# A change to a kernel

A Trainium2 kernel in raw Bass. Each change is traced through the code before it is run; then its result is given, and at the end why.

## The inputs

From the reference program:

~~~python
D_MODEL = 1024
BATCH = 1
SEQ = 256
DEPTH = 1
CHUNK = 64
N_META = 16
BLOCK = math.gcd(N_META, CHUNK)
N_MIXERS = 2
N_LAYERS_A = (DEPTH + N_MIXERS - 1) // N_MIXERS
N_LAYERS_B = DEPTH // N_MIXERS
EPS = 1e-6
D_FF = 2816
A_HEADS = 8
A_DK = D_MODEL // 2 // A_HEADS
A_DV = D_MODEL // A_HEADS
A_CONV = 4
A_QK = A_HEADS * A_DK
A_V = A_HEADS * A_DV
A_COLS = 2 * A_QK + 2 * A_V + 2 * A_HEADS
B_HEADS = 8
B_DK = 128
B_DV = D_MODEL // B_HEADS
B_F = B_HEADS * B_DK
B_I = B_HEADS * B_DV
B_COLS = 2 * B_F + 2 * B_I
DEPTH_2 = 2
HEAD_DIM = 64
N_ATT_HEADS = 8
ATT_WIDTH = N_ATT_HEADS * HEAD_DIM
N_CONV_GROUPS = 8
CONV_WIDTH = 512
MIX_WIDTH = ATT_WIDTH + CONV_WIDTH
IN_COLS = 4 * ATT_WIDTH + 4 * CONV_WIDTH
CONV_K = 3
DILATED_CONFIGS = ((128, 1), (512, 4), (2048, 16))
NUM_BUCKETS = 32
MAX_DISTANCE = 1024
Q_BLOCK = 128
_drawn_inputs = setup_inputs
def setup_inputs(seed=0):
    out = dict(first_inputs(seed))
    for name, value in second_inputs(seed + 1).items():
        if name != "x":
            out[name + "_2"] = value
    return out
def setup_inputs(seed=0):
    import zlib
    import numpy as np
    out = dict(_drawn_inputs(seed))
    spreads = {}
    factors = {'a_conv_b': 3.932, 'rel_bias_2': 3.425, 'post_norm_g_2': 4.11}
    for name, (base, spread) in spreads.items():
        noise = np.random.default_rng([zlib.crc32(name.encode()), seed]).standard_normal(out[name].shape)
        drawn = base * np.exp(spread * noise) if base else spread * noise
        out[name] = __import__('jax').numpy.asarray(drawn.astype(out[name].dtype))
    for name, factor in factors.items():
        out[name] = (out[name] * factor).astype(out[name].dtype)
    return out
~~~

## The kernel

This version passes the check below. Parts that the changes do not touch are left out, as marked.

~~~python
from contextlib import ExitStack
from functools import partial
import numpy as np
import concourse.bass as bass
from concourse import mybir
F32 = mybir.dt.float32
F32R = mybir.dt.float32r
ALU = mybir.AluOpType
ACT = mybir.ActivationFunctionType
AX_X = mybir.AxisListType.X
P = 128
D = 1024
KT = D // P
S = 256
NMETA = 16
T = S + NMETA
DFF = 2816
NF = DFF // P
NH = 8
EPS = 1e-6
NEG = -1.0e30
CH = 1024
NB_FFN = 2 * NF + NF
NB_A = 25 + 8
NB_L = 40
NCHUNK = 2 * NB_FFN + NB_A + 2 * NB_L
NADA = 48
V_NG = 0
V_CW = V_NG + 48
V_CB = V_CW + 32
V_BADA = V_CB + 8
V_PRE = V_BADA + 48
V_POST = V_PRE + 16
V_CW2 = V_POST + 16
V_C = V_CW2 + 24
V_GB = V_C + 8
NVEC = V_GB + 2
C_ID = 0
C_ONE = C_ID + 128
C_MASK = C_ONE + 128
C_E3 = C_MASK + 272
C_FOLD = C_E3 + 8
NCONST = C_FOLD + 128
def bucket_of(rel):
    n = np.abs(rel)
    nf = np.maximum(n, 1).astype(np.float32)
    large = 8 + (np.log(nf / np.float32(8)) / np.float32(np.log(1024 / 8)) * np.float32(8)).astype(np.int32)
    large = np.minimum(large, 15)
    return np.where(rel > 0, 16, 0) + np.where(n < 8, n, large)
def shape_constants():
# ... lines 51 to 57 left out
    c[:, C_FOLD:C_FOLD + 128] = np.tile(np.eye(32), (4, 4))
    rel = np.arange(-255, 256)
    mult = (np.abs(rel) <= 64).astype(np.float64) + (rel % 4 == 0) + (rel % 16 == 0)
# ... lines 61 to 64 left out
class Eng:
    def __init__(self, sem):
        self.sem, self.n, self.ops, self.seen = sem, 0, [], {}
    def wait(self, *marks):
        for m in marks:
            if m is not None and self.seen.get(id(m[0]), 0) < m[1]:
                self.seen[id(m[0])] = m[1]
                self.ops.append((None, m))
    def __call__(self, fn, *after):
        self.wait(*after)
        self.n += 1
        self.ops.append((fn, (self.sem, 1)))
        return (self.sem, self.n)
    def quiet(self, fn, *after):
        self.wait(*after)
        self.ops.append((fn, None))
    def dma(self, fn, mark, *after):
        self.wait(*after)
        self.ops.append((fn, (mark[0], 16)))
        return mark
    def replay(self, eng):
        for fn, m in self.ops:
            if fn is None:
                eng.wait_ge(m[0], m[1])
            elif m is None:
                fn()
            else:
                fn().then_inc(m[0], m[1])
def build(nc, xT, wst, wada, vec, cst, tab, rb, outT):
    ctx = ExitStack()
    with ctx:
        def sb(name, shape, dt=F32, c=ctx):
            return c.enter_context(nc.sbuf_tensor(name, shape, dt))
        def sem(name):
            return ctx.enter_context(nc.semaphore(name))
        NRAW, NW, NADR = 5, 5, 3
        raw = sb("raw", [P, NRAW, CH])
        w1 = sb("w1", [P, NW, CH], F32R)
        w2 = sb("w2", [P, NW, CH], F32R)
        hT = sb("hT", [P, KT, T])
        u1 = sb("u1", [P, KT, T], F32R)
        u2 = sb("u2", [P, KT, T], F32R)
        yg = sb("yg", [P, KT, T])
# ... lines 108 to 116 left out
        tmp = sb("tmp", [P, 4, T])
# ... lines 118 to 130 left out
        ps = ctx.enter_context(nc.psum_tensor("ps", [P, 8, 512], F32))
# ... lines 132 to 141 left out
        drt = nc.dram_tensor("bias_rows", [NH, 512], F32)
        m_x = []
        def load_x(q):
            m_x.extend(2 * [sp.dma(partial(nc.sync.dma_start, hT[:, 2 * q:2 * q + 2, :], xT[:, 2 * q:2 * q + 2, :]),
                                   (s_x[q], 16))])
        st = {"load": 0, "split": 0, "use": 0}
        used, split, freed, upper = {}, {}, {}, {}
        landed = {}
        def load():
            c = st["load"]
            st["load"] += 1
            m = (s_raw[c % NRAW], 16 * (c // NRAW + 1))
            landed[c] = sp.dma(partial(nc.sync.dma_start, raw[:, c % NRAW, :], wst[c]), m, freed.get(c - NRAW))
        def advance(upto):
            while st["split"] <= min(upto, NCHUNK - 1):
                c = st["split"]
                st["split"] += 1
                while st["load"] < min(c + NRAW, NCHUNK):
                    load()
                r, a, b = raw[:, c % NRAW, :], w1[:, c % NW, :], w2[:, c % NW, :]
                m = upper[c] = act(partial(nc.scalar.copy, a, r), landed[c], used.get(c - NW))
                split[c] = freed[c] = dve(partial(nc.vector.tensor_tensor, b, r, a.bitcast(F32), ALU.subtract),
                                          m, landed[c], used.get(c - NW))
        def chunk(ahead=NW - 1):
            c = st["use"]
            st["use"] += 1
            if ahead:
                advance(c + ahead)
            pe.wait(split[c])
            return c
        def done_chunk(c, mark):
            used[c] = mark
        free = {b: None for b in range(8)}
        rot = [0]
        def take():
            b = rot[0] % 4
            rot[0] += 1
            return b
        def tile_products(out, c, kt, x1, x2, first, last, mark):
            o = (kt % 8) * P
            a, b = w1[:, c % NW, o:o + P], w2[:, c % NW, o:o + P]
            pe.quiet(partial(nc.tensor.matmul, out, a, x1, start=first, stop=False))
            pe.quiet(partial(nc.tensor.matmul, out, a, x2, start=False, stop=False))
            f = partial(nc.tensor.matmul, out, b, x1, start=False, stop=last)
            return pe(f) if mark else pe.quiet(f)
        HB = 3
        ready = []
        def head(x1, x2, n, high, low, order=range(KT), hook=None, nb=HB):
            c_ = [chunk(0 if i else NW - 1) for i in range(nb)]
            b_ = [take() for _ in range(nb)]
            pe.wait(*[free[b] for b in b_])
            if high is um1:
                dense(6)
            order = list(order)
            for i, kt in enumerate(order[:KT - 1]):
# ... lines 197 to 200 left out
                for b, c in zip(b_, c_):
                    for w in (w1, w2):
                        pe.quiet(partial(nc.tensor.matmul, ps[:, b, 0:n], w[:, c % NW, o:o + P], x1[:, kt, :],
                                         start=i == 0 and w is w1, stop=False))
                pe.wait(low[kt])
                for b, c in zip(b_, c_):
# ... lines 207 to 212 left out
            for b, c in zip(b_, c_):
                m = tile_products(ps[:, b, 0:n], c, kt, x1[:, kt, :], x2[:, kt, :], False, True, True)
                done_chunk(c, m)
                ready.append((b, m))
        def block(x1, x2, n, mid=None, at=KT - 2, ahead=NW - 1):
            if ready:
# ... lines 219 to 222 left out
            for kt in range(KT):
                if mid and kt == at:
                    mid()
                m = tile_products(ps[:, b, 0:n], c, kt, x1[:, kt, :], x2[:, kt, :], kt == 0, kt == KT - 1,
# ... lines 227 to 229 left out
        def row_of_tiles(n_out, n_k, x1, x2, n, evac, after, paired=True):
# ... lines 231 to 237 left out
            for j in range(n_out):
                b = take()
                pe.wait(free[b])
                for kt in range(n_k):
                    if j == n_out - 1 and n == T and kt in (8, 12, 16):
                        first_boundary_sums(kt // 4 - 2)
                    elif j == n_out - 1 and n == S and kt == n_k // 2:
                        early_sums(n, paired)
                    pe.wait(after[kt] if j == 0 else None)
# ... lines 247 to 253 left out
                evac(j, b, m)
        ad = {"load": 0, "use": 0}
        sb_acc, sb_adr = {}, []
        ada_used, ada_land, acc_m = {}, {}, {}
        def ada_load():
            k = ad["load"]
            ad["load"] += 1
            adr = sb_adr[k // 24]
            ada_land[k] = sp.dma(partial(nc.sync.dma_start, adr[:, k % NADR, :], wada[k]),
                                 (s_ada[k % NADR], 16 * (k // NADR + 1)), ada_used.get(k - NADR))
        def ada_step(acc, guard=None):
            k = ad["use"]
            ad["use"] += 1
            kt, third = (k % 24) // 3, k % 3
            a, w, c = acc[:, 1024 * third:1024 * third + 1024], sb_adr[k // 24][:, k % NADR, :], cact[:, kt:kt + 1]
# ... lines 269 to 276 left out
        def ada_fold(third, acc, tr):
            a = slice(1024 * third, 1024 * third + 1024)
            m = dve(partial(nc.vector.transpose, tr[:, a], acc[:, a]), acc_m[third])
            part_m[third] = dve(partial(nc.vector.tensor_reduce, part[:, 32 * third:32 * third + 32],
                                        tr[:, a].rearrange("p (c f) -> p c f", f=32), AX_X, ALU.add),
                                m, part_m.get("used"))
        def ada_sums(l):
            pe.wait(free[4], m_fold, *[part_m[t] for t in range(3)])
            m = pe(partial(nc.tensor.matmul, ps[:, 4, 256:352], cs[:, C_FOLD:C_FOLD + 128], part[:, :], start=True,
                           stop=True))
            part_m["used"] = m
            for a in range(4):
                p = slice(32 * a, 32 * a + 32)
                mm = dve(partial(nc.vector.tensor_tensor, mod[p, 24 * l:24 * l + 24], ps[p, 4, 256 + a:352:4],
                                 vc[p, V_BADA + 24 * l:V_BADA + 24 * l + 24], ALU.add), m, m_vec)
            free[4] = mod_m[l] = mm
        def warm(count):
            pe.wait(free[4], m_cst)
            for _ in range(count):
                pe.quiet(partial(nc.tensor.matmul, ps[:, 4, 0:128], ones, ones, start=True, stop=True))
        def dense(count):
            pe.wait(free[4], m_dz)
            for _ in range(count):
                pe.quiet(partial(nc.tensor.matmul, ps[:, 4, 0:256], dz[:, 0:128], dz[:, :], start=True, stop=True))
        mod_m, part_m = {}, {}
        sqr, sgr, hyr = [None] * 4, [None] * 2, [None] * 2
        state = {"sqi": 0}
        def tok_tiles(n):
            return [(0, 128), (128, 256)] + ([(256, 272)] if n == T else [])
        def sum_tiles(n):
            return [(16, 144), (144, 272), (0, 16)] if n == T else [(0, 128), (128, 256)]
        SUM_Y, SUM_G, SUM_C = (0, 2, 4), (1, 3, 5), (0, 1, 2)
        def column_sums(bank, src, n, w, cols, first, last, *after):
            pe.wait(*after, free[bank] if first else None)
            tt = sum_tiles(n)
            nw = w[1] - w[0]
            for j, (a, e) in enumerate(tt):
                f = partial(nc.tensor.matmul, ps[0:e - a, bank, cols[j]:cols[j] + nw], src[:, a:e],
                            wts[:, w[0]:w[1]], start=(first and j == 0), stop=last, skip_group_check=True)
                m = pe(f) if j == len(tt) - 1 else pe.quiet(f)
            return m
        W_ONE, W_TWO = (0, 1), (1, 2)
        late = []
        def evac_tile(src, n, off, k, gain, gw, after, paired):
            i, i2 = state["sqi"] % 4, state["sqi"] % 2
            state["sqi"] += 1
            h, y = hT[:, k, off:off + n], yg[:, k, 0:n]
            to_yg = partial(nc.scalar.mul, y, src, gain)
            last = k == KT - 1
            pooled = not paired or gw
            if k == 0 and pooled:
                state["ya"] = act(partial(nc.scalar.activation, sqa[:, 0, 0:n], src, ACT.Square), after,
                                  state.get("early"))
                if paired:
                    state["ga"] = act(partial(nc.scalar.activation, sqa[:, 1, 0:n], src, ACT.Square, scale=gain))
            else:
                q = act(partial(nc.scalar.activation, sq[:, i, 0:n], src, ACT.Square), after, sqr[i])
            if not pooled:
                w = (W_MIX + 2 * k, W_MIX + 2 * k + 2)
                def row_sums():
                    sqr[i] = state["sum"] = column_sums(7, sq[:, i, :], n, w, SUM_Y, k == 0, last, q)
                if not last:
                    late.append(row_sums)
            elif 0 < k and not last:
                sqr[i] = state["ya"] = pool(partial(nc.gpsimd.tensor_tensor, sqa[:, 0, 0:n], sqa[:, 0, 0:n],
                                                    sq[:, i, 0:n], ALU.add), q, state["ya"])
                if paired:
                    q = act(partial(nc.scalar.activation, sqg[:, i2, 0:n], src, ACT.Square, scale=gain), sgr[i2])
                    sgr[i2] = state["ga"] = pool(partial(nc.gpsimd.tensor_tensor, sqa[:, 1, 0:n], sqa[:, 1, 0:n],
                                                         sqg[:, i2, 0:n], ALU.add), q, state["ga"])
            if not last:
                my = act(to_yg, after)
                if paired and k == 0:
                    state["ca"] = dve(partial(nc.vector.tensor_tensor, sqa[:, 2, 0:n], y, h, ALU.mult), my,
                                      state.get("early"))
                elif paired:
                    c = dve(partial(nc.vector.tensor_tensor, hyg[:, i2, 0:n], y, h, ALU.mult), my, hyr[i2])
                    hyr[i2] = state["ca"] = dve(partial(nc.vector.tensor_tensor, sqa[:, 2, 0:n], sqa[:, 2, 0:n],
                                                        hyg[:, i2, 0:n], ALU.add), c, state["ca"])
                return my
            c = None
            if not paired:
                warm(2)
                sqr[i] = state["sum"] = column_sums(7, sq[:, i, :], n, W_ONE, SUM_Y, False, True, q)
            else:
                if n == T:
                    dense(4)
                else:
                    state["early"] = column_sums(5, sqa[:, 2, :], n, W_TWO, SUM_C, True, False, state["ca"])
                if pooled:
                    sqr[i] = state["sum"] = column_sums(7, sq[:, i, :], n, gw, SUM_Y, False, True, q)
                else:
                    row_sums()
                c = dve(partial(nc.vector.scalar_tensor_tensor, hyg[:, i2, 0:n], src, gain, h, ALU.mult,
                                ALU.mult), q, hyr[i2])
                hyr[i2] = state["sum_c"] = column_sums(5, hyg[:, i2, :], n, W_TWO, SUM_C, False, True, c)
            return act(to_yg, after, c)
        def early_sums(n, paired):
            while late:
                late.pop(0)()
            if "ya" in state:
                column_sums(7, sqa[:, 0, :], n, W_ONE, SUM_Y, True, False, state.pop("ya"))
                state["early"] = (pe.sem, pe.n)
                if paired:
                    state["early"] = column_sums(7, sqa[:, 1, :], n, W_ONE, SUM_G, False, False, state["ga"])
        def first_boundary_sums(part):
            if part == 0:
                state["early"] = column_sums(7, sqa[:, 0, :], T, W_ONE, SUM_Y, True, False, state.pop("ya"))
            elif part == 1:
                state["early"] = column_sums(7, sqa[:, 1, :], T, W_ONE, SUM_G, False, False, state["ga"])
            else:
                state["early"] = column_sums(5, sqa[:, 2, :], T, W_TWO, SUM_C, True, False, state["ca"])
        def spread(bank, n, col, m):
            for j, (a, e) in enumerate(sum_tiles(n)):
                mm = pe(partial(nc.tensor.transpose, ps[:, bank, a:e], col[0:e - a, j:j + 1].broadcast_to([e - a, P]),
                                cs[0:e - a, C_ID:C_ID + e - a]), m, free[bank])
            return mm
        def rms_first(n, eps_of, fill=None):
            nt = len(sum_tiles(n))
            if eps_of is None:
                m = dve(partial(nc.vector.tensor_scalar, sst[:, 0:2], ps[:, 7, 0:4:2], EPS, None, ALU.add),
                        state["sum"], state.get("pow"))
            else:
                m = dve(partial(nc.vector.tensor_tensor, sst[:, 0:2], ps[:, 7, 0:4:2], eps_of[:, 0:2], ALU.add),
                        state["sum"], state.get("pow"))
                if nt == 3:
                    m = dve(partial(nc.vector.tensor_tensor, sst[0:16, 2:3], ps[0:16, 7, 4:5], eps_of[0:16, 2:3],
                                    ALU.add))
            m1 = state["pow"] = pool(partial(nc.gpsimd.tensor_tensor, rst[:, 0:nt], sst[:, 0:nt], eps3[:, 0:nt],
                                             ALU.pow), m, m_eps, state.get("bc"))
            mc = dve(partial(nc.vector.tensor_copy, sums[:, 0:4], ps[:, 7, 0:4]))
            if nt == 3:
                mc = dve(partial(nc.vector.tensor_copy, sums[0:16, 4:6], ps[0:16, 7, 4:6]))
            free[7] = mc
            mc = dve(partial(nc.vector.tensor_copy, sums[:, 6:8], ps[:, 5, 0:2]), state["sum_c"])
            if nt == 3:
                mc = dve(partial(nc.vector.tensor_copy, sums[0:16, 8:9], ps[0:16, 5, 2:3]))
            free[5] = mc
            if fill:
                fill(0)
                dense(1)
            else:
                dense(4)
            state["bc"] = r1 = spread(6, n, rst, m1)
            return r1, m1, mc
        def rms_second(n, m1, mc):
            nt = len(sum_tiles(n))
            rows = [P, P, 16]
            dve.wait(mc, m1)
            for j in range(nt):
                p = rows[j]
                g, c = SUM_G[j], 6 + SUM_C[j]
                mt = dve(partial(nc.vector.scalar_tensor_tensor, sst[0:p, j:j + 1], sums[0:p, g:g + 1],
                                 rst[0:p, j:j + 1], sums[0:p, c:c + 1], ALU.mult, ALU.add))
            dve.wait(mt)
            for j in range(nt):
                p = rows[j]
                mt = dve(partial(nc.vector.scalar_tensor_tensor, msh[0:p, j:j + 1], sst[0:p, j:j + 1],
                                 rst[0:p, j:j + 1], msh[0:p, j:j + 1], ALU.mult, ALU.add), state.get("pow2"))
            mt = dve(partial(nc.vector.tensor_scalar, msh[:, 0:nt], msh[:, 0:nt], EPS, None, ALU.max), mt)
            m2 = state["pow2"] = pool(partial(nc.gpsimd.tensor_tensor, rst2[:, 0:nt], msh[:, 0:nt], eps3[:, 0:nt],
                                              ALU.pow), mt, state.get("bc2"))
            return m2, mt
        def rms_pair(n, eps_of=None, fill=None):
            r1, m1, mc = rms_first(n, eps_of, fill)
            m2, _ = rms_second(n, m1, mc)
            if fill:
                fill(1)
                dense(3)
            else:
                dense(6)
            r2 = state["bc2"] = spread(5, n, rst2, m2)
            return r1, r2
        tmpr = [None] * 4
        ustate = {"use": None}
        um, um1 = {}, {}
        def normalise(n, off, gain, shift, r_mark, h_marks, extra=None, step=None, bank=6):
            out = []
            for k in range(KT):
                i = k % 4
                if step:
                    step(k)
                m = dve(partial(nc.vector.scalar_tensor_tensor,
                    tmp[:, i, 0:n], hT[:, k, off:off + n], gain(k), ps[:, bank, 0:n], ALU.mult, ALU.mult),
                    r_mark, h_marks[k], tmpr[i], extra)
                last = m
                if shift is None and k == 0:
                    a = dve(partial(nc.vector.scalar_tensor_tensor, u1[:, k, 0:n], hT[:, k, off:off + n], gain(k),
                                    ps[:, bank, 0:n], ALU.mult, ALU.mult), ustate["use"])
                elif shift is None:
                    a = act(partial(nc.scalar.copy, u1[:, k, 0:n], tmp[:, i, 0:n]), m, ustate["use"])
                elif k == 0:
                    a = dve(partial(nc.vector.tensor_scalar, u1[:, k, 0:n], tmp[:, i, 0:n], shift(k), None, ALU.add),
                            m, ustate["use"])
                else:
                    a = act(partial(nc.scalar.activation, u1[:, k, 0:n], tmp[:, i, 0:n], ACT.Identity,
                                                                  bias=shift(k)), m, ustate["use"])
                out.append((k, i, a, shift and shift(k)))
                um1[k] = a
                if k >= 1:
                    low(out, n)
            free[bank] = last
            low(out, n)
            return None
        def add_and_normalise(n, off, ygm, hm, gain, shift, extra=None, eps_of=None, fill=None):
            r1, r2 = rms_pair(n, eps_of, fill)
            mul, res = {}, {}
            def scaled(k):
                if k < KT:
                    mul[k] = dve(partial(nc.vector.tensor_tensor, yg[:, k, 0:n], yg[:, k, 0:n], ps[:, 6, 0:n],
                                         ALU.mult), r1, ygm[k])
                    if k == KT - 1:
                        free[6] = mul[k]
            def added(k):
                if k < KT:
                    eng, e = (dve, nc.vector) if k in (0, 4) else (pool, nc.gpsimd)
                    res[k] = eng(partial(e.tensor_tensor, hT[:, k, off:off + n], hT[:, k, off:off + n],
                                         yg[:, k, 0:n], ALU.add), mul[k], hm[k])
            def step(k):
                if k == 0:
                    scaled(0)
                    added(0)
                scaled(k + 1)
                added(k + 1)
            normalise(n, off, gain, shift, r2, res, extra, step, 5)
            return [res[k] for k in range(KT)]
        def add_and_weigh(n, off, ygm, hm, gain):
            r1, m1, mc = rms_first(n, None)
            mul, res, scale = {}, {}, {}
            def scaled(k):
                mul[k] = dve(partial(nc.vector.tensor_tensor, yg[:, k, 0:n], yg[:, k, 0:n], ps[:, 6, 0:n], ALU.mult),
                             r1, ygm[k])
                eng, e = (dve, nc.vector) if k in (0, 1, 4) else (pool, nc.gpsimd)
                res[k] = eng(partial(e.tensor_tensor, hT[:, k, off:off + n], hT[:, k, off:off + n], yg[:, k, 0:n],
                                     ALU.add), mul[k], hm[k])
            scaled(0)
            for k in range(KT):
                if k < KT - 1:
                    scaled(k + 1)
                h, u = hT[:, k, off:off + n], u1[:, k, 0:n]
                um1[k] = act(partial(nc.scalar.mul, u, h, gain(k)), res[k], ustate["use"])
                um[k] = dve(partial(nc.vector.scalar_tensor_tensor, u2[:, k, 0:n], h, gain(k), u.bitcast(F32),
                                    ALU.mult, ALU.subtract), um1[k])
                if k == 1:
                    scale["pow"], m = rms_second(n, m1, mc)
                    dve(partial(nc.vector.tensor_scalar, eps0[:, 0:2], msh[:, 0:2], EPS, None, ALU.mult), m)
            free[6] = mul[KT - 1]
            def spread_scale(i):
                if i == KT // 2:
                    m = state["bc2"] = spread(5, n, rst2, scale["pow"])
                    first["r"] = free[5] = dve(partial(nc.vector.tensor_copy, r0[:, 0:n], ps[:, 5, 0:n]), m)
            return [res[k] for k in range(KT)], spread_scale
        def low(out, n):
            k, i, a, s = out.pop(0)
            if s is None:
                m = dve(partial(nc.vector.tensor_tensor, u2[:, k, 0:n], tmp[:, i, 0:n],
                                                        u1[:, k, 0:n].bitcast(F32), ALU.subtract), a)
            else:
                m = dve(partial(nc.vector.scalar_tensor_tensor, u2[:, k, 0:n], tmp[:, i, 0:n], s,
                                                               u1[:, k, 0:n].bitcast(F32), ALU.add,
                                                               ALU.subtract), a)
            tmpr[i] = m
            um[k] = m
        first, r0 = {}, tmp[:, 2, :]
        def first_input(k):
            g = vc[:, V_NG + k:V_NG + k + 1]
            um1[k] = act(partial(nc.scalar.mul, u1[:, k, :], hT[:, k, :], g), m_x[k], m_vec)
            um[k] = dve(partial(nc.vector.scalar_tensor_tensor, u2[:, k, :], hT[:, k, :], g,
                                u1[:, k, :].bitcast(F32), ALU.mult, ALU.subtract), um1[k], m_x[k], m_vec)
        first_pooled = 5
        def first_square(k):
            i = k % 4
            if k == 0:
                first["acc"] = act(partial(nc.scalar.activation, sqa[:, 0, :], hT[:, 0, :], ACT.Square), m_x[0])
                return
            q = act(partial(nc.scalar.activation, sq[:, i, :], hT[:, k, :], ACT.Square), m_x[k], sqr[i])
            if k < first_pooled:
                sqr[i] = first["acc"] = pool(partial(nc.gpsimd.tensor_tensor, sqa[:, 0, :], sqa[:, 0, :],
                                                     sq[:, i, :], ALU.add), q, first["acc"])
            elif k == first_pooled:
                first["sq"] = q
            else:
                p = (k - 1) % 4
                first["sq"] = sqr[p] = dve(partial(nc.vector.tensor_tensor, sq[:, i, :], sq[:, p, :], sq[:, i, :],
                                                   ALU.add), q, first["sq"])
        def first_sums():
            i = (KT - 1) % 4
            state["early"] = column_sums(7, sqa[:, 0, :], T, W_ONE, SUM_Y, True, False, first["acc"], m_wts)
            m = sqr[i] = column_sums(7, sq[:, i, :], T, W_ONE, SUM_Y, False, True, first["sq"])
            m = dve(partial(nc.vector.tensor_scalar, sst[:, 0:2], ps[:, 7, 0:4:2], EPS, None, ALU.add), m)
            m = dve(partial(nc.vector.tensor_scalar, sst[0:16, 2:3], ps[0:16, 7, 4:5], EPS, None, ALU.add))
            free[7] = m
            dve.wait(m)
            dve(partial(nc.vector.tensor_copy, msh[:, 0:3], sst[:, 0:3]))
            dve(partial(nc.vector.tensor_scalar, eps0[:, 0:3], sst[:, 0:3], EPS, None, ALU.mult))
            first["pow"] = state["pow"] = pool(partial(nc.gpsimd.tensor_tensor, rst[:, 0:3], sst[:, 0:3],
                                                       eps3[:, 0:3], ALU.pow), m, m_eps)
        def first_spread():
            m = state["bc"] = spread(6, T, rst, first["pow"])
            first["r"] = free[6] = dve(partial(nc.vector.tensor_copy, r0, ps[:, 6, 0:T]), m)
        load()
        m_vec = sp.dma(partial(nc.sync.dma_start, vc[:, :], vec), (s_in[2], 16))
        for q in range(4):
            load_x(q)
        load()
        load()
        m_cst = sp.dma(partial(nc.sync.dma_start, cs[:, 0:C_MASK], cst[:, 0:C_MASK]), (s_in[0], 16))
        m_eps = pool(partial(nc.gpsimd.memset, eps3[:, :], -0.5))
        m_dz = dve(partial(nc.vector.tensor_copy, dz[:, :], eps3[:, 0:1].broadcast_to([P, 256])), m_eps)
        m_sst = pool(partial(nc.gpsimd.memset, sst[:, :], 1.0))
        pool(partial(nc.gpsimd.tensor_tensor, rst[:, :], sst[:, :], eps3[:, :], ALU.pow), m_sst, m_eps)
        dve.wait(m_sst)
        m_th = act(partial(nc.scalar.activation, tmp[:, 0, 0:8], vc[:, V_C:V_C + 8], ACT.Tanh, scale=0.5), m_vec)
        m_t = dve(partial(nc.vector.scalar_tensor_tensor, tmp[:, 1, 0:8], tmp[:, 0, 0:8], 1.0, vc[:, V_C:V_C + 8],
                                                         ALU.add, ALU.mult), m_th, m_vec)
        m_cact = dve(partial(nc.vector.tensor_scalar, cact[:, :], tmp[:, 1, 0:8], 0.5, None, ALU.mult), m_t)
        for i, g in enumerate((1, 5)):
            m_gh = dve(partial(nc.vector.tensor_scalar, gh[:, 8 * i:8 * i + 8],
                                                                vc[:, V_NG + 8 * g:V_NG + 8 * g + 8],
                                                                0.5, None, ALU.mult))
        tmpr[0] = tmpr[1] = m_cact
        dve(partial(nc.vector.memset, wts[:, :], 1.0 / D))
        m_wts = dve(partial(nc.vector.memset, wts[:, 1:2], 2.0 / D), (dve.sem, dve.n))
        W_MIX = 6
        def gain_weight(c, g, n=1):
            dve(partial(nc.vector.scalar_tensor_tensor, wts[:, c + 1:c + 2 * n:2], g, 1.0 / D, g, ALU.mult, ALU.mult),
                (dve.sem, dve.n))
            return (c, c + 2)
        w_ffn = [gain_weight(2, gh[:, 7:8]), gain_weight(4, gh[:, 15:16])]
        gain_weight(W_MIX, vc[:, V_NG + 24:V_NG + 32], KT)
        advance(0)
        for k in range(KT):
            first_input(k)
        advance(1)
        for k in range(4):
            first_square(k)
        advance(2)
        for k in range(4, KT):
            first_square(k)
        rbs = sb("rbs", [NH, 32])
        btf = Bt[:, :, :].rearrange("p k t -> p (k t)")
        tb, brow = btf[0:NH, 0:512], btf[0:NH, 512:1024]
        m_msk = sp.dma(partial(nc.sync.dma_start, cs[:, C_MASK:C_FOLD], cst[:, C_MASK:C_FOLD]), (s_msk, 16))
        m_fold = sp.dma(partial(nc.sync.dma_start, cs[:, C_FOLD:NCONST], cst[:, C_FOLD:NCONST]), (s_fold, 16))
        m_tb = sp.dma(partial(nc.sync.dma_start, tb, tab), (s_in[3], 16))
        m_rb = sp.dma(partial(nc.sync.dma_start, rbs[:, :], rb), (s_in[4], 16))
        bucket = bucket_of(np.arange(-255, 256))
        steps = [0] + [i for i in range(1, 511) if bucket[i] != bucket[i - 1]] + [512]
        def bias_rows():
            pool.wait(m_tb, m_rb)
            for a, e in zip(steps[:-1], steps[1:]):
                j = int(bucket[a])
                m = pool(partial(nc.gpsimd.tensor_scalar, brow[:, a:e], tb[:, a:e], rbs[:, j:j + 1], None, ALU.add))
            dst = bass.AP(tensor=drt, offset=0, ap=[[512, NH], [1, 512]])
            br_m["d"] = sp.dma(partial(nc.sync.dma_start, dst, brow), (s_in[5], 16), m)
        def bias_tile(h, w):
            src = bass.AP(tensor=drt, offset=512 * h, ap=[[1, P], [1, 384]])
            return sp.dma(partial(nc.sync.dma_start, Bt[:, h, :], src), (s_in[5], 32 + 16 * h), w)
        br_m = {}
        def first_blocks(x1, x2):
            out = []
            def f(w, c, kt, x, **kw):
                return partial(nc.tensor.matmul, ps[:, b, 0:T], w[:, c % NW, kt * P:kt * P + P], x[:, kt, :], **kw)
            for c in range(2):
                st["use"] += 1
                b = take()
                if c:
                    advance(NW - 1)
                pe.wait(free[b], upper[c])
                for kt in range(KT):
                    pe.quiet(f(w1, c, kt, x1, start=kt == 0, stop=False), um1[kt])
                    if not c:
                        dense(1)
                for last in range(2):
                    if last == c:
                        pe.wait(split[c])
                    for kt in range(KT):
                        e = last == 1 and kt == KT - 1
                        if last == c:
                            g = f(w2, c, kt, x1, start=False, stop=e)
# ... lines 657 to 660 left out
                done_chunk(c, m)
                out.append((b, m))
            def sums():
                pe.wait(m_cst)
                first_sums()
            out.append(block(x1, x2, T, sums, ahead=2))
            out.append(block(x1, x2, T, first_spread, KT - 4, 3))
            return out
        def ffn(n, gh_of, guard, hm, off, gw, hook=None):
            fx = ExitStack()
            h1 = sb(f"h1_{n}", [P, NF, n], F32R, fx)
            h2 = sb(f"h2_{n}", [P, NF, n], F32R, fx)
            sb_acc[n] = sb(f"acc_{n}", [P, 3072], F32, fx)
            sb_adr.append(sb(f"adr_{n}", [P, NADR, CH], F32, fx))
            hf = sb(f"hf_{n}", [P, 2, n], F32, fx)
            si = sb(f"si_{n}", [P, 2, n], F32, fx)
            fx.close()
            x1, x2 = u1[:, :, 0:n], u2[:, :, 0:n]
            pend = []
            hfr, sir, early = [None, None], [None, None], []
# ... lines 681 to 688 left out
            def finish():
                j, m = pend.pop(0)
                i = j % 2
                a = act(partial(nc.scalar.copy, h1[:, j, :], hf[:, i, :]), m)
                hmk[j] = hfr[i] = dve(partial(nc.vector.tensor_tensor, h2[:, j, :], hf[:, i, :],
                                                                 h1[:, j, :].bitcast(F32), ALU.subtract), a)
# ... lines 695 to 699 left out
            for j in range(NF):
                i = j % 2
                if (j % 3 and (n == T or j > 2)) or (n == S and j in (3, 6)):
                    ada_step(acc)
                if n == T and j == 8:
                    bias_rows()
                bg, mg = early.pop(0) if early else block(x1, x2, n)
                bu, mu = early.pop(0) if early else block(x1, x2, n)
                z = free[bg] = dve(partial(nc.vector.tensor_tensor, zg[:, i, 0:n], ps[:, bg, 0:n], r0[:, 0:n],
                                           ALU.mult), mg, first["r"], sir[i])
                if n == S and j < 2:
                    advance(st["use"] + 1 + j)
                s = sir[i] = act(partial(nc.scalar.activation, si[:, i, :], zg[:, i, 0:n], ACT.Silu), z, hfr[i])
                m = free[bu] = dve(partial(nc.vector.tensor_tensor, hf[:, i, :], si[:, i, :], ps[:, bu, 0:n],
                                                                   ALU.mult), s, mu, hfr[i])
                pend.append((j, m))
                if len(pend) > 1:
                    finish()
            ustate["use"] = mu
            finish()
            act.wait(m_gh)
            def evac(j, b, mk):
                while j < 4 and 0 < ad["use"] % 24 < (17, 20, 22, 24)[j]:
                    ada_step(acc)
                if 3 <= j < 6:
                    ada_fold(j - 3, acc, sb_adr[-1].rearrange("p a c -> p (a c)"))
                if j == 6:
                    ada_sums(0 if n == T else 1)
                free[b] = ygm[j] = evac_tile(ps[:, b, 0:n], n, off, j, gh_of(j), gw, mk, True)
            ygm = {}
            row_of_tiles(KT, NF, h1, h2, n, evac, hmk)
            return ygm
        def vg(i):
            return lambda k: vc[:, V_NG + 8 * i + k:V_NG + 8 * i + k + 1]
# ... lines 734 to 743 left out
        SW = sb("SW", [P, 4, 640], F32, ax)
# ... lines 745 to 760 left out
        dve.wait(pe_done)
        x1, x2 = u1[:, :, :], u2[:, :, :]
        mz = dve(partial(nc.vector.memset, zp[:, :, 0:3], 0.0))
        act.wait((dve.sem, dve.n))
# ... lines 765 to 794 left out
        def log_gates(stage):
            if stage == 0:
                m = dve(partial(nc.vector.tensor_scalar, fx_, fx_, vc[0:8, V_GB + 1:V_GB + 2], None, ALU.add), m_f0)
                gm["ab"] = act(partial(nc.scalar.activation, t1, fx_, ACT.Abs), m)
            elif stage == 1:
                m = act(partial(nc.scalar.activation, t2, t1, ACT.Exp, scale=-1.0), gm["ab"])
                gm["l"] = act(partial(nc.scalar.activation, t1, t2, ACT.Ln, bias=cs[0:8, C_ONE:C_ONE + 1]), m)
            elif stage == 2:
                m = dve(partial(nc.vector.scalar_tensor_tensor, t2, fx_, 0.0, t1, ALU.min, ALU.subtract), gm["l"])
                m_on = dve(partial(nc.vector.memset, on, 1.0))
# ... lines 805 to 820 left out
        for j in range(8):
# ... lines 822 to 835 left out
            qkm[j] = cvr[i] = act(partial(nc.scalar.activation, qk[:, j, :], cv[:, i, :], ACT.Silu,
                                          bias=vc[:, V_CB + j:V_CB + j + 1]), c)
            pend_v.append((j, mv))
            br_m["w"] = bias_tile(j, br_m["d"])
        m_a, m_nM = gm["a"], gm["nM"]
        ogm = {}
        def gate_block(h):
            b, m = block(x1[:, :, 16:T], x2[:, :, 16:T], S)
            ogm[h] = free[b] = act(partial(nc.scalar.activation, og[:, h, :], ps[:, b, 0:S], ACT.Tanh, scale=0.5), m)
# ... lines 845 to 857 left out
        COL = [(0, 0, 0, 256, 128), (368, 368, 112, 256, 128), (256, 624, 240, 256, 16)]
# ... lines 859 to 908 left out
        def output(h):
# ... lines 910 to 916 left out
            a = act(partial(nc.scalar.copy, y1[:, h, :], og[:, h, :]), m)
            pend_y.append((h, a))
            yw1[h] = a
            if len(pend_y) > 1:
                low_y()
        def low_y():
            h, a = pend_y.pop(0)
            yw[h] = dve(partial(nc.vector.tensor_tensor, y2[:, h, :], og[:, h, :], y1[:, h, :].bitcast(F32),
                                ALU.subtract), a)
# ... lines 926 to 930 left out
        for h in range(NH):
# ... lines 932 to 935 left out
            sums_over_keys(h)
            if h % 2 == 0 and h < NH - 2:
                weights(h // 2 + 1)
        output(NH - 3)
        ustate["use"] = swr[3]
        ygm = {}
        def last_outputs(i):
            if i in (2, 4):
                output(5 + i // 2)
            elif i == 5:
                low_y()
        def evac_mix(gain, ygm, paired=True):
            def evac(j, b, mk_):
                free[b] = ygm[j] = evac_tile(ps[:, b, 0:S], S, 16, j, gain(j), None, mk_, paired)
            return evac
        row_of_tiles(KT, KT, y1, y2, S, evac_mix(vg(3), ygm), (yw1, yw, range(KT), last_outputs))
# ... lines 952 to 954 left out
        def layer_gains(l):
            dve.wait(mod_m[l])
            m_G = dve(partial(nc.vector.scalar_tensor_tensor,
                G2[:, l, :], mod[:, 24 * l + 8:24 * l + 16], 1.0, vc[:, V_PRE + 8 * l:V_PRE + 8 * l + 8],
                ALU.add, ALU.mult))
            m_G = dve(partial(nc.vector.tensor_tensor,
                GP2[:, l, :], mod[:, 24 * l + 16:24 * l + 24], vc[:, V_POST + 8 * l:V_POST + 8 * l + 8], ALU.mult))
            if l == 0:
                gain_weight(W_MIX, GP2[:, l, :], KT)
            return m_G
# ... lines 965 to 967 left out
        def gain_rows(half):
            b = take()
            pe.wait(m_G[1], free[b])
            for j in range(4):
                k = 4 * half + j
                m = pe(partial(nc.tensor.transpose, ps[:, b, 128 * j:128 * j + 128],
                               GP2[:, 1, k:k + 1].broadcast_to([P, P]), ident))
            last["g"] = free[b] = act(partial(nc.scalar.copy, grow[:, 512 * half:512 * half + 512], ps[:, b, :]), m)
        def token_outputs(m1, m2, mx1, mx, hm):
            order = (0, 1, 2, 4, 5, 6, 3, 7)
            bank = [[take(), take()] for _ in range(2)]
            done = {}
            def products(i, c, t):
                kt = order[i]
                pe.wait(mx1[kt], mx[kt])
                x, y = m1[:, kt, 128 * t:128 * t + 128], m2[:, kt, 128 * t:128 * t + 128]
                for hf in range(2):
                    a, b = w1[:, c % NW, 512 * hf:512 * hf + 512], w2[:, c % NW, 512 * hf:512 * hf + 512]
                    out = ps[:, bank[t][hf], :]
                    pe.quiet(partial(nc.tensor.matmul, out, x, a, start=i == 0, stop=False))
                    pe.quiet(partial(nc.tensor.matmul, out, x, b, start=False, stop=False))
                    done[t, hf] = pe(partial(nc.tensor.matmul, out, y, a, start=False, stop=i == KT - 1))
                return done[t, 1]
            def rows_of_h(t):
                for k in range(KT):
                    b = 4 + 2 * t + k // 4
                    if k % 4 == 0:
                        pe.wait(free[b], m_cst)
                    last["h", t] = pe(partial(nc.tensor.transpose, ps[:, b, 128 * (k % 4):128 * (k % 4) + 128],
                                              hT[:, k, 16 + 128 * t:144 + 128 * t], ident), hm[k])
            st4 = sums[:, 0:4]
            def finish(t):
                gy = [ygf[:, 1024 * t + 512 * hf:1024 * t + 512 * hf + 512] for hf in range(2)]
                q = []
                for hf in range(2):
                    q.append(act(partial(nc.scalar.activation, gy[hf], ps[:, bank[t][hf], :], ACT.Square, scale=1.0 / 32,
                                         accum_out=st4[:, 2 * t + hf:2 * t + hf + 1]), done[t, hf]))
                def weighed(hf):
                    return dve(partial(nc.vector.tensor_tensor, gy[hf], ps[:, bank[t][hf], :],
                                       grow[:, 512 * hf:512 * hf + 512], ALU.mult), q[hf], last["g"])
                weighed(0)
# ... lines 1009 to 1020 left out
                return m
            pe.wait(*[free[b] for b2 in bank for b in b2])
            early = KT - NW
            for i in range(early):
# ... lines 1025 to 1028 left out
            for i in range(early, KT):
                cc.append(chunk())
                products(i, cc[-1], 0)
            rows_of_h(0)
# ... lines 1033 to 1037 left out
        def layer(l, ygm, hm):
# ... lines 1039 to 1049 left out
            PT = sb(f"PT{l}", [P, 2, 2, S], F32, lx)
# ... lines 1051 to 1062 left out
            dve.wait((act.sem, act.n))
            x1, x2 = u1[:, :, 0:S], u2[:, :, 0:S]
            qm, ex, nrm, ptm, mx, mx1 = {}, {}, {}, {}, {}, {}
            head(x1, x2, S, um1, um, nb=4)
            for j in range(8):
# ... lines 1068 to 1070 left out
                if j < 2:
                    advance(st["use"] + 1 + j)
            pe.wait(free[5], free[6])
            for c4 in range(4):
                c = chunk()
                for kk in range(2):
                    kt = 2 * c4 + kk
                    a, bw = w1[:, c % NW, 512 * kk:512 * kk + 512], w2[:, c % NW, 512 * kk:512 * kk + 512]
                    for tt in range(2):
                        for n_, (xx, ww) in enumerate(((x1, a), (x1, bw), (x2, a))):
                            f = (partial(nc.tensor.matmul,
                                ps[:, 5 + tt, :], xx[:, kt, 128 * tt:128 * tt + 128], ww,
                                start=kt == 0 and n_ == 0, stop=kt == 7 and n_ == 2))
                            end = tt == 1 and n_ == 2 and kk == 1
                            m = pe(f) if end else pe.quiet(f)
                done_chunk(c, m)
# ... lines 1087 to 1090 left out
            def silu2(dst, b, m, w, wr=None):
                a = act(partial(nc.scalar.activation, w, ps[:, b, 0:S], ACT.Tanh, scale=0.5), m, wr)
                q = free[b] = dve(partial(nc.vector.scalar_tensor_tensor, dst, w, 1.0, ps[:, b, 0:S], ALU.add,
                                                                         ALU.mult), a)
                return q
# ... lines 1096 to 1116 left out
            def weights2(k):
                for h in (2 * k, 2 * k + 1):
                    i = h % 4
                    r_ = dve(partial(nc.vector.reciprocal, st_[:, i, 4:6], st_[:, i, 2:4]), ex[h])
                    for t in range(2):
                        nrm[h] = pool(partial(nc.gpsimd.tensor_scalar, Sb[:, i, t, :], Sb[:, i, t, :],
                                              st_[:, i, 4 + t:5 + t], None, ALU.mult), r_)
            def transposes(h):
                i = h % 4
                pe.wait(free[5], nrm[h])
                for j in range(2):
                    for t in range(2):
                        mt = pe(partial(nc.tensor.transpose,
                            ps[:, 5, S * j + 128 * t:S * j + 128 * t + 128], Sb[:, i, t, 128 * j:128 * j + 128],
                            ident))
                sbr[i] = mt
                ptm[h] = free[5] = act(partial(nc.scalar.copy, PT[:, h % 2, :, :],
                                                          ps[:, 5, :].rearrange("p (j q) -> p j q", q=S)),
                                   mt, ptr[h % 2])
            def values(k):
                pe.wait(ptm[2 * k], ptm[2 * k + 1], mV, free[6])
                for j in range(2):
                    for e in range(2):
                        h, hp = 2 * k + e, 64 * e
                        mo = pe(partial(nc.tensor.matmul, ps[hp:hp + 64, 6, 0:S], Vt[:, j, 64 * h:64 * h + 64],
                                        PT[:, e, j, :], start=j == 0, stop=j == 1, skip_group_check=True))
                ptr[0] = ptr[1] = mo
                dve.wait(mx.get(k - 2))
                m = free[6] = dve(partial(nc.vector.scalar_tensor_tensor,
                    at[:, k % 2, :], sg[:, k, :], 0.5, ps[:, 6, S - 1::-1], ALU.mult, ALU.mult), mo, sgm[k])
                todo.append(partial(split_mix, k, at[:, k % 2, :], m))
            def split_mix(k, src, m):
                a = act(partial(nc.scalar.copy, m1[:, k, :], src), m)
                mx1[k] = a
                mx[k] = pool(partial(nc.gpsimd.tensor_tensor, m2[:, k, :], src, m1[:, k, :].bitcast(F32),
                                     ALU.subtract), a)
                return mx[k]
# ... lines 1154 to 1157 left out
            def split_conv(j, m):
                cm["x"] = split_mix(4 + j, cw_[:, 2, :], m)
            wr = None
            for at_ in range(21):
                k, part = at_ // 4, at_ % 4
                if part in (0, 1) and 0 < k < 5:
                    transposes(2 * k - 2 + part)
                if part == 0 and k < 4:
                    scores(k)
                if part == 1 and k < 4:
                    weights2(k)
                if part == 3 and 0 < k:
                    values(k - 1)
                while todo:
# ... lines 1172 to 1182 left out
                if part == 0:
                    cm["u"] = free[b] = act(partial(nc.scalar.copy, cw_[:, 0, :], ps[:, b, 0:S]), m, cm.get("cu"))
                elif part == 1:
                    cm["cu"] = free[b] = dve(partial(nc.vector.tensor_tensor, cu[:, 1:S + 1], cw_[:, 0, :],
                                                     ps[:, b, 0:S], ALU.mult), m, cm["u"], cm.get("t"))
# ... lines 1188 to 1191 left out
                    cm["t"] = dve(partial(nc.vector.scalar_tensor_tensor, cw_[:, 1, :], cu[:, 2:S + 2], cwt(2),
                                          cw_[:, 1, :], ALU.mult, ALU.add), m)
                elif part == 2:
                    cm["b"] = free[b] = dve(partial(nc.vector.scalar_tensor_tensor, cw_[:, 2, :], cw_[:, 1, :], 0.5,
                                                    ps[:, b, 0:S], ALU.mult, ALU.mult), m, cm["t"], cm.get("x"))
                else:
# ... lines 1198 to 1201 left out
                    cm["x"] = None
                    todo.append(partial(split_conv, j, m))
            ustate["use"] = (pe.sem, pe.n)
            if l == 1:
                return None, token_outputs(m1, m2, mx1, mx, hm)
# ... lines 1207 to 1215 left out
            def _(e):
                sp.replay(e)
            @blk.tensor
            def _(e):
                pe.replay(e)
            @blk.vector
            def _(e):
                dve.replay(e)
            @blk.scalar
            def _(e):
                act.replay(e)
            @blk.gpsimd
            def _(e):
                pool.replay(e)
def kernel(x, meta_tokens, norm_gains, ffn_w_in, ffn_w_out, a_w_in, a_conv_w, a_conv_b, a_gate_b, a_w_out,
# ... lines 1231 to 1234 left out
    A = np.asarray
    def cols(w):
        w = A(w)
        n = w.shape[1] // P
        return w.reshape(KT, P, n, P).transpose(2, 1, 0, 3).reshape(n, P, CH)
    def tiles(w):
        w = A(w)
        k = w.shape[0] // P
        t = w.reshape(k, P, KT, P).transpose(2, 0, 1, 3).reshape(k * KT // 8, 8, P, P)
        return t.transpose(0, 2, 1, 3).reshape(-1, P, CH)
    def ffn_chunks(i):
        g = cols(A(ffn_w_in)[0, i])
        gu = np.stack([g[:NF], g[NF:]], 1).reshape(2 * NF, P, CH)
        return [gu, tiles(A(ffn_w_out)[0, i])]
# ... lines 1249 to 1256 left out
    for l in range(2):
        w = A(w_in_2)[l]
        parts.append(cols(w[:, 0:1024]))
        parts.append(w[:, 1024:1536].reshape(4, 2, P, 512).transpose(0, 2, 1, 3).reshape(4, P, CH))
        parts.append(cols(w[:, 1536:2048]))
        q = cols(w[:, 2048:4096]).reshape(4, 4, P, CH)
        parts.append(np.stack([q[0], q[2], q[1], q[3]], 1).reshape(16, P, CH))
        if l == 0:
            parts.append(tiles(A(w_out_2)[l]))
        else:
            parts.append(A(w_out_2)[l].reshape(KT, P, D)[[0, 1, 2, 4, 5, 6, 3, 7]])
    wst = np.ascontiguousarray(np.concatenate(parts, 0))
    wada = np.ascontiguousarray(A(w_ada_2).reshape(2 * KT, P, 3, CH).transpose(0, 2, 1, 3).reshape(NADA, P, CH))
    def col(v):
        v = A(v)
        return v.reshape(-1, P).T
# ... lines 1273 to 1283 left out
    aps = [nc.dram_tensor(k, list(v.shape), F32, kind="ExternalInput").ap() for k, v in arrays.items()]
    out = nc.dram_tensor("outT", [S, D], F32, kind="ExternalOutput").ap()
# ... lines 1286 to 1289 left out
~~~

## The check

Each version is built for the chip and then run in the instruction-level simulator with its race detector on. The run must end, and the outputs must be finite and agree with the reference within bounds. A version can fail by a data race, a semaphore race, a deadlock, NaN or inf, wrong values, a read of memory that it has not written, or a refusal by the build. The simulator fills memory that was never written with NaN and refuses most reads of bytes that still belong to an earlier tile.

## Change 1, to the kernel above

~~~diff
--- before.py
+++ after.py
@@ -456,19 +456,19 @@
                 i = k % 4
                 if step:
                     step(k)
+                if shift is None and k == 0:
+                    a = dve(partial(nc.vector.scalar_tensor_tensor, u1[:, k, 0:n], hT[:, k, off:off + n], gain(k),
+                                    ps[:, bank, 0:n], ALU.mult, ALU.mult), r_mark, h_marks[k], ustate["use"])
                 m = dve(partial(nc.vector.scalar_tensor_tensor,
                     tmp[:, i, 0:n], hT[:, k, off:off + n], gain(k), ps[:, bank, 0:n], ALU.mult, ALU.mult),
                     r_mark, h_marks[k], tmpr[i], extra)
                 last = m
-                if shift is None and k == 0:
-                    a = dve(partial(nc.vector.scalar_tensor_tensor, u1[:, k, 0:n], hT[:, k, off:off + n], gain(k),
-                                    ps[:, bank, 0:n], ALU.mult, ALU.mult), ustate["use"])
-                elif shift is None:
+                if shift is None and k:
                     a = act(partial(nc.scalar.copy, u1[:, k, 0:n], tmp[:, i, 0:n]), m, ustate["use"])
-                elif k == 0:
+                elif shift and k == 0:
                     a = dve(partial(nc.vector.tensor_scalar, u1[:, k, 0:n], tmp[:, i, 0:n], shift(k), None, ALU.add),
                             m, ustate["use"])
-                else:
+                elif shift:
                     a = act(partial(nc.scalar.activation, u1[:, k, 0:n], tmp[:, i, 0:n], ACT.Identity,
                                                                   bias=shift(k)), m, ustate["use"])
                 out.append((k, i, a, shift and shift(k)))
~~~

### Trace

1. The diff has three hunks, all in `normalise`.
 - (a) For `shift is None and k == 0`, the DVE write of `u1[:, 0]` moves ahead of the DVE write of `tmp[:, 0]`. Its waits become `r_mark, h_marks[k], ustate["use"]`.
 - (b) The copy branch becomes `if shift is None and k:`.
 - (c) The shifted branches become `elif shift and k == 0` and `elif shift`.
 - No shape, bank, semaphore or buffer is added. Touched: `u1`, `tmp`, `hT`, `ps[:, bank]` with bank 5, and the DVE counter.

2. Branch coverage. With `shift` None: k=0 sets `a` at the new place and matches no later branch; k=1..7 take the copy. With `shift` a callable, which is truthy: k=0 takes `tensor_scalar` and k=1..7 the activation. `a` is set on every trip, so (b) and (c) change nothing.

3. Is the moved `u1` write itself ordered? It reads `ps[:, bank, 0:n]`, `hT[:, 0]` and the gain. `r_mark` covers the spread into PSUM, `h_marks[0]` covers the residual sum (DVE, since k=0 is in `(0, 4)`), and `ustate["use"]` covers earlier readers of `u1`. The operands are those of the old instruction, so legality is unchanged. `extra` now falls only on the `tmp` write. The call that passes None for `shift` lies in left-out lines, so what `extra` holds there is unknown; nothing is rested on it.

4. Is bank release still right? `last = m` ends as the k=7 `tmp` write, and `free[bank] = last` carries a DVE count later than the k=0 `u1` read. That read is covered.

5. Who consumes `a`? `out.append((k, i, a, ...))` stores it, `um1[0] = a` goes to PE, and `low` uses it as its only wait:
`m = dve(partial(nc.vector.tensor_tensor, u2[:, k, 0:n], tmp[:, i, 0:n], u1[:, k, 0:n].bitcast(F32), ALU.subtract), a)`.
PE reading `u1[:, 0]` after `um1[0]` is correct. `low`, however, reads both `u1[:, 0]` and `tmp[:, 0]`.

6. Counts by hand, with the DVE count N before the k=0 writes. Before the change: `tmp[0]` is N+1 and `u1[0]` is N+2, so waiting for N+2 covers both. After the change: `u1[0]` is N+1 and `tmp[0]` is N+2. `low` for k=0 waits for N+1 only, one short of the write of `tmp[:, 0]`.

7. Does another wait lift DVE to N+2 before that `low`? Run trip k=1 through `add_and_normalise`.
 - `step(1)` issues `scaled(2)` on DVE (N+3), waiting `r1` and `ygm[2]`, which are PE and ACT marks set earlier. `added(2)` goes to the pool.
 - `tmp[:, 1]` (N+4) waits `r_mark`, `h_marks[1]`, `tmpr[1]` and `extra`. `h_marks[1]` is the pool's `res[1]`, which waited `mul[1]`; `scaled(1)` was issued in `step(0)`, so its count is at most N. `tmpr[1]` is from an earlier use, and `extra` was fixed before the call.
 - `u1[:, 1]` is an ACT copy waiting N+4, but DVE does not wait for it before `low` runs for k=0.
 - `low` for k=0 is N+5, waiting N+1.
 None of these brings N+2 back to DVE, directly or through the pool, PE or ACT.

8. Does DVE program order suffice? The Trainium skill, VectorE page, says the DRAIN is not a data-visibility fence and a same-engine read-after-write needs a semaphore. It adds that one intervening DVE op removed the stale read in a measurement, and here two stand between (`scaled(2)` and `tmp[:, 1]`). That bears on values; it supplies no ordering edge. The kernel waits on its own DVE counter for such pairs even with work in between, as `hyr[i2]`, `tmpr[i]` and the `state["ca"]` chain show. The access to `tmp[:, 0]` is therefore left without an order.

9. Remaining places. For k=1..7 `a` is an ACT mark whose instruction waited `m`, so `low` gets the `tmp` write transitively. With a shift at k=0, `tensor_scalar` waits `m` and comes after it. `tmpr[0]` becomes the mark of `low`, so the rewrite of `tmp[:, 0]` at k=4 waits for that read. No wait cycle arises, since no mark is awaited before its instruction is issued.

10. Weighing: the one fault is the k=0 `low` reading `tmp[:, 0]` behind a mark that precedes its writer. It holds on every schedule in which the unshifted path runs, and the dedicated `shift is None` branches indicate that path is used. Values would probably still be right in the simulator, so the race detector is the first to object. The forecast is a data race on `tmp` between two vector instructions.

Verdict before the run: it fails with a data race (chance of passing: 8 in 100).

### Result

The version failed with a data race.

~~~text
RaceCondition: Single-core race (core 0)
READ(tmp) without proper synchronization with prior op WRITE(tmp) which is DVE instruction #227, but this READ is only synchronized with DVE instructions through #226.
Prior Instruction I-7905 : DVE TensorScalarPtr out=[dt.float32@tmp_set:[[1088, 128], [1, 272]]] in=[dt.float32@hT_set:[[2176, 128], [1, 272]], dt.float32@vc_set+16:[[202, 128], [1, 1]], dt.float32@ps_set+2560:[[4096, 128], [1, 272]]] op0=AluOpType.mult reverse0=False op1=AluOpType.mult reverse1=False apply_transpose=False is_tensor_scalar_addr=False is_scalar_tensor_tensor=True is_tensor_tensor_scan=False negate_second_output=False  update:S[s_dve]++1
Current Instruction I-7910 : DVE TensorTensor wait:S[s_dve]>=226 out=[dt.float32r@u2_set:[[2176, 128], [1, 272]]] in=[dt.float32@tmp_set:[[1088, 128], [1, 272]], dt.float32@u1_set:[[2176, 128], [1, 272]]] op=AluOpType.subtract  update:S[s_dve]++1
~~~

## Trying a fix

Step 6 found this fault: `tmp[:, 0]` is written by DVE #227 (I-7905), its N+2, while `low` in I-7910 waits only for 226, its N+1. The repair must give `low` the later mark `m`, which also covers `u1`, leaving `um1[0]` early.

~~~diff
--- before.py
+++ after.py
@@ -472,5 +472,5 @@
                     a = act(partial(nc.scalar.activation, u1[:, k, 0:n], tmp[:, i, 0:n], ACT.Identity,
                                                                   bias=shift(k)), m, ustate["use"])
-                out.append((k, i, a, shift and shift(k)))
+                out.append((k, i, m if shift is None and k == 0 else a, shift and shift(k)))
                 um1[k] = a
                 if k >= 1:
~~~

For the unshifted k=0, `low` now waits for DVE 227, which covers the `tmp` write and the `u1` write at 226. Both are issued before it, so no deadlock arises, and no instruction or count is added. All other entries keep `a`. The remaining risk is `extra`, which the moved `u1` write no longer waits for and whose value lies in left-out lines; the detector reached I-7910 without objecting to that write. Chance of passing: 94 in 100.

The patched version passed the check.

The run confirms that `m` gives the unshifted k=0 `low` the order it lacked, and no second fault showed; the patched version was not run on a chip. The patch cures the fault without excess order: `m` is already issued ahead of that `low` on DVE, and the early `u1` write and `um1[0]` stay, so nothing is given up. What `extra` holds remains in left-out lines.

## Why change 1 failed

The deciding rule, from the message, is that DVE issue order does not count as synchronisation: a read needs an explicit drain, or waits that reach, directly or through another engine's waits, the count of each write it depends on. In the passing kernel the `u1` write came second, so its mark covered both writes, and `low` could rest on `a` alone.

On a chip, two DVE ops (`scaled(2)` and the `tmp[:, 1]` write) stand between. The VectorE page of the Trainium skill reports that one intervening op removed the stale read in its measured cases, so the failure is likely the checker's alone; not run.

The trace in hindsight. The forecast was right. Step 6 decided it, with N at 225. Step 7's search for another wait holds up: `res[1]` reaches back only to `mul[1]`, at count N.

Step 8 is false in one illustration: "such pairs", said of read-after-write, with `hyr[i2]` and `tmpr[i]` as examples. Those marks guard slot reuse, a write after a read; of the three, only the `state["ca"]` chain is read-after-write. Step 1 also miscounts: the diff prints one hunk, with three edits in it; nothing later rests on that.

The result settles that two intervening DVE ops do not satisfy the checker, and that the unshifted path runs, which step 10 only inferred.

To carry over. When two compute writes on one engine are swapped, check every consumer that waits on a single mark to cover both: that mark must be the one of the write now issued last, or one ordered after it, unless another wait or an explicit drain already covers that write.
